# A change to a kernel

A Trainium2 kernel in raw Bass. Each change is traced through the code before it is run; then its result is given, and at the end why.

## The inputs

From the reference program:

~~~python
D_MODEL = 1024
BATCH = 1
SEQ = 512
DEPTH = 1
DEC_BATCH = 8
DEC_SEQ = 8
PAST_LEN = 1024
PAGE_SIZE = 128
HEAD_DIM = 64
MIX_WIDTH = D_MODEL
GROUP_WIDTH = MIX_WIDTH // 4
N_GROUP_HEADS = GROUP_WIDTH // HEAD_DIM
H_RWKV = N_GROUP_HEADS
H_FOX = N_GROUP_HEADS
H_MOBA = N_GROUP_HEADS
H_SB = N_GROUP_HEADS
H_ATT = H_FOX + H_MOBA + H_SB
RWKV_DECAY_RANK = 64
RWKV_A_RANK = 64
RWKV_GATE_RANK = 128
N_RWKV_COLS = 3 * GROUP_WIDTH + RWKV_DECAY_RANK + RWKV_A_RANK + RWKV_GATE_RANK
N_IN = N_RWKV_COLS + 3 * H_ATT * HEAD_DIM + H_FOX
D_FF = 4 * D_MODEL
MOBA_BLOCK = 256
MOBA_TOPK = 3
Q_BLOCK = 128
MOBA_Q_BLOCK = 64
RMS_EPS = 1e-6
RWKV_GN_EPS = 64e-5
RWKV_DECAY_OFFSET = 0.5
FORGET_BIAS = 3.0
POOL_NUM = 5
POOL_DEN = 4
kernel_name = 'hybrid_rwkv7_fox_moba_stickbreaking_step'
~~~

The reference program's inputs, by name, type and shape:

~~~text
x_prompt: float32 [1, 512, 1024]
x_sample: float32 [8, 8, 1024]
cache_kv: float32 [1, 80, 128, 2, 12, 64]
cache_logf: float32 [1, 80, 128, 4]
state_wkv: float32 [1, 8, 4, 64, 64]
state_shift: float32 [1, 8, 1024]
page_table: int32 [8, 8]
attn_norm: float32 [1, 1024]
w_in: float32 [1, 1024, 3332]
rwkv_mu: float32 [1, 1024]
rwkv_w0: float32 [1, 256]
rwkv_w_up: float32 [1, 64, 256]
rwkv_a0: float32 [1, 256]
rwkv_a_up: float32 [1, 64, 256]
rwkv_g_up: float32 [1, 128, 256]
rwkv_k_k: float32 [1, 256]
rwkv_k_a: float32 [1, 256]
rwkv_r_k: float32 [1, 4, 64]
rwkv_gn_w: float32 [1, 256]
rwkv_gn_b: float32 [1, 256]
q_norm: float32 [1, 8, 64]
k_norm: float32 [1, 8, 64]
b_forget: float32 [1, 4]
w_out: float32 [1, 1024, 1024]
mlp_norm: float32 [1, 1024]
w_mlp_up: float32 [1, 1024, 4096]
w_mlp_down: float32 [1, 4096, 1024]
~~~

## The kernel

This version passes the check below. Parts that the changes do not touch are left out, as marked.

~~~python
from contextlib import ExitStack
import numpy as np
import concourse.bass as bass
from concourse import mybir
F32 = mybir.dt.float32
I32 = mybir.dt.int32
F32R = mybir.dt.float32r
ALU = mybir.AluOpType
ACT = mybir.ActivationFunctionType
AX = mybir.AxisListType
D = 1024
SEQ, DB, DT = 512, 8, 8
NS = DB * DT
T = SEQ + NS
PAST, PAGE = 1024, 128
NPG = PAST // PAGE
# ... lines 17 to 22 left out
CH = 64
NCH = T // CH
# ... lines 25 to 31 left out
KEYS = PAST + NS
# ... lines 33 to 38 left out
K_ID, K_ONE, K_CAU, K_STR, K_ID64 = 0, 128, 256, 384, 512
K_IOTA = 576
N_CST = 580
R_SU, R_IU, R_LEV, R_L1, R_L1T, R_BM = 0, 576, 1152, 1472, 1536, 1600
N_RC = 2112
S_MASK, S_HB, S_IOTA, S_QBD = 0, 256, 512, 516
N_SC = S_QBD
NG_B = 4
A_FROM = 23
N_W = 3 * 4096 + 64
N_PC = 64
def constants():
    p = np.arange(128)
    cst = np.zeros((128, N_CST), np.float32)
# ... lines 53 to 59 left out
    rc = np.zeros((128, N_RC), np.float32)
    same = q[:, None] // DT == t[None, :] // DT
    for at, keep in ((R_SU, q[:, None] < t[None, :]), (R_IU, q[:, None] <= t[None, :])):
# ... lines 63 to 75 left out
    for g in range(2):
        for strict in range(2):
            seen = (t[None, :] % DT < r[:, None]) if strict else (t[None, :] % DT <= r[:, None])
            ok = (t[None, :] // DT == 4 * g + owner[:, None]) & seen
            c0 = S_MASK + (2 * g + strict) * 64
            sc[:, c0:c0 + 64] = np.where(ok, 0, NEG)
        for row in range(32):
# ... lines 83 to 88 left out
def build(nc, d, o):
    ctx = ExitStack()
    with ctx:
        def sb(name, shape, dt=F32):
            return ctx.enter_context(nc.sbuf_tensor(name, shape, dt))
        def sem(name):
            return ctx.enter_context(nc.semaphore(name))
        cst = sb("cst", [128, N_CST])
# ... lines 97 to 99 left out
        rc = sb("rc", [128, N_RC])
# ... lines 101 to 108 left out
        with ExitStack() as before:
            W, HM, QK, AR = (before.enter_context(nc.sbuf_tensor(n, shape, F32)) for n, shape in (
# ... lines 111 to 117 left out
        WH = sb("WH", [128, 2, 2048], F32R)
# ... lines 119 to 129 left out
        PS = ctx.enter_context(nc.psum_tensor("PS", [128, 8 * 512], F32))
# ... lines 131 to 139 left out
        def slot(n):
            if n >= 17:
                return Wf[:, 4096 + (n - 17) * 2 * T:4096 + (n - 16) * 2 * T].rearrange("p (a t) -> p a t", a=2)
            return AR[:, n, :].rearrange("p (a t) -> p a t", a=2)
        def chunked(n):
            return slot(n).rearrange("p a (c s) -> p a c s", s=CH)
# ... lines 146 to 188 left out
        S0 = X4[:, 0:1024].rearrange("p (a b i) -> p a b i", a=2, b=DB)
        hexp = X4[:, 1024:2048].rearrange("p (a b i) -> p a b i", a=2, b=DB)
        uexp = AR[:, 7, 0:1024].rearrange("p (a b i) -> p a b i", a=2, b=DB)
# ... lines 192 to 222 left out
        Z = [[ARf[:, at2 + x * KEYS:at2 + (x + 1) * KEYS] for x in range(3)], [Zw[:, 0, :], Zw[:, 1, :], X4[:, 0:KEYS]]]
        T1 = ARf[:, at1:at1 + KEYS]
# ... lines 225 to 239 left out
        G = [usf[:, 1664:2176], rc[:, 1600:2112]]
# ... lines 241 to 244 left out
        def u_form(e, low):
# ... lines 246 to 248 left out
            else:
                at = 8 * SEQ + s * 2048 + 1024 * low
                ap = U[:, at:at + 1024]
# ... lines 252 to 267 left out
        v_step = sem("v_step")
# ... lines 269 to 290 left out
        lact = sem("lact")
        lora_ps = sem("lora_ps")
        lora_ev = sem("lora_ev")
        kksq_ready = sem("kksq_ready")
        hs_ps = sem("hs_ps")
        hs_ev = sem("hs_ev")
        kkstd_ready = sem("kkstd_ready")
        bonus_in = sem("bonus_in")
        exp_in = sem("exp_in")
        exp_out = sem("exp_out")
        ops_ready = sem("ops_ready")
        c_ps = sem("c_ps")
        c_ev = sem("c_ev")
        x_ev = sem("x_ev")
        ltm_ready = sem("ltm_ready")
        masked_ready = sem("masked_ready")
        logf_in = sem("logf_in")
        logf_a = sem("logf_a")
        logf_ready = sem("logf_ready")
        gnstd_ready = sem("gnstd_ready")
        rw_done = sem("rw_done")
        s1_ready = sem("s1_ready")
        lt_ps = sem("lt_ps")
# ... lines 314 to 318 left out
        sums_out = nc.dram_tensor("sums_out", [4, SEQ], F32, kind="Internal").ap()
# ... lines 320 to 394 left out
        QC = 384
        QH = QC // 2
        QW = [QC] * 5 + [QC + 4]
        P_COLS = [(N_RW, QC), (0, QC), (QC, QC), (2 * QC, N_RW - 2 * QC)]
# ... lines 399 to 409 left out
        def part(whole, i, low):
            cols = P_COLS[i][1]
            at = (i % 2) * (N_W // 2 + 32) + (0 if low else 8 * cols)
# ... lines 413 to 456 left out
        FIRST_UP = [(14336, 16384), (4608, 6656)]
        def mlp_place(ring, q):
# ... lines 459 to 461 left out
            at = FIRST_UP[q][int(ring is WH)]
# ... lines 463 to 511 left out
        def orows(name, i, c0, c1):
            t0, nr = TILES[i]
            if i < 4:
                return o[name + "_prompt"][t0:t0 + nr, c0:c1]
            return o[name + "_sample"][:, c0:c1]
        def pair(n, width=2 * 288):
            return PS[:, n * 1024:(n + 1) * 1024].rearrange("p (a t) -> p a t", a=2)[:, :, 0:width // 2]
        def page_at(eng, n):
            return bass.ds(eng.value_load(pt_sb[0:1, n:n + 1], min_val=0, max_val=d["cache_kv"].shape[1] - 1), 1)
        def halves(ap):
            return ap.rearrange("p (a t) -> p a t", a=2)
        STEPS = [(k, a) for k in ("LT", "L", "ArbT", "LkT", "ArkT", "Vt", "KQt", "BEt", "KEt") for a in (0, 1)]
        for lev in range(5):
            STEPS += [(f"{k}{lev}", a) for k in (("W", "dX", "dXT") if lev < 4 else ("W", "dXT")) for a in (0, 1)]
        STEPS += [(k, a) for k in ("T1", "HT", "H", "G", "MT", "N") for a in (0, 1)]
# ... lines 527 to 532 stand in the diff
        def by_act(n):
            return sum(kind in BY_ACT for kind, a in STEPS[:n])
        def evacuated(eng, n):
            if n - by_act(n):
                eng.wait_ge(c_ev, n - by_act(n))
            if by_act(n):
                eng.wait_ge(x_ev, by_act(n))
        UNITS = [(qt, j) for qt in range(3) for j in range(H_ATT // 2)] + [(3, j) for j in (0, 4, 1, 5, 2, 3)]
        NU = len(UNITS)
# ... lines 542 to 548 left out
        NB_G = DB // NG_B
# ... lines 550 to 569 left out
        ACT_ITEMS = items("""
# ... lines 571 to 580 left out
            F0 Zx4 Zx5 T0 At23 Mh0 Mh1 Wo1 Mh2 Mh3 Mh4 Mh5 Mh6 F1 Mh7 T1
# ... lines 582 to 604 left out
        def page_wait(eng, kind, s):
            at = page_slot(kind, s)
            same = [x for x in PAGES[:PAGES.index((kind, s)) + 1] if page_slot(*x) == at]
            eng.wait_ge(in_page[at], 64 * len(same))
        def load_pages(eng, kind, s):
            at = page_slot(kind, s)
# ... lines 611 to 623 left out
            for bb in range(NG_B):
                src = d["cache_kv"][0, homes[bb], :, int(kind == "V"), :, :]
                eng.dma_start(ring4[at][:, bb, :], src.rearrange("n t h c -> (n t) (h c)")).then_inc(in_page[at], 64 // NG_B)
# ... lines 627 to 637 left out
        def _(sp):
            for i, (t0, nr) in enumerate(TILES):
                sp.dma_start(xin[0:nr, i, :], xrows(i)).then_inc(in_x[i], 16)
                if i == 0:
                    sp.dma_start(cst[:, :], d["cst"]).then_inc(in_cst, 16)
                    sp.dma_start(prm[:, :], d["prm"]).then_inc(in_prm, 16)
                elif i == 1:
                    c0, cols = P_COLS[0]
                    for n, k in enumerate(P_PARTS):
                        sp.dma_start(piece_raw(0)[:, k, :], w_in[:, k, c0:c0 + cols]).then_inc(in_wp[n], 16)
            def load_piece(i):
                if i >= 2:
                    sp.wait_ge(*piece_used(i - 2))
                c0, cols = P_COLS[i]
                sp.dma_start(piece_raw(i), w_in[:, :, c0:c0 + cols]).then_inc(in_w[i % 2], 16)
# ... lines 653 to 666 left out
            sp.dma_start(rc[:, 0:RC_KEPT], d["rc"][:, 0:RC_KEPT]).then_inc(in_rc, 16)
# ... lines 668 to 672 left out
            sp.dma_start(knorm, d["k_norm"].rearrange("l h d -> l (h d)").to_broadcast([128, 512])).then_inc(in_kn, 16)
# ... lines 674 to 676 left out
            sp.dma_start(rc[:, RC_KEPT:], d["rc"][:, RC_KEPT:]).then_inc(in_rc, 16)
# ... lines 678 to 682 left out
            for h in range(4):
                sp.dma_start(cb[:, h, :], sums_out[h:h + 1, :].to_broadcast([128, SEQ])).then_inc(in_cb, 16)
            sp.wait_ge(in_const, 16 * 2)
            load_forgets(sp, 0, in_lf)
            sp.wait_ge(c_ps, AT["U", 1] + 1)
            load_pages(sp, "K", 0)
            sp.wait_ge(masked_ready, 2)
            sp.dma_start(rc[:, 0:N_SC], d["sc"]).then_inc(in_sc, 16)
            sp.wait_ge(c_ps, AT["Y", 1] + 1)
# ... lines 692 to 729 left out
        def _(pool):
            ADD = ALU.add
# ... lines 732 to 756 left out
            for g in (2, 3):
                pool.wait_ge(qk_normed, 5 * (g + 1))
                for i, (t0, nr) in enumerate(TILES):
                    c0 = (g - 2) * QC
# ... lines 761 to 785 left out
        def _(pe):
            mm, turn = nc.tensor.matmul, nc.tensor.transpose
            pe.wait_ge(in_cst, 16)
            def turn_row(i):
# ... lines 790 to 793 left out
                base = 2048 + (i % 2) * 1024
# ... lines 795 to 876 left out
            def turn_qk(g, tiles):
                for t in tiles:
# ... lines 879 to 887 left out
                    base = turned_bank(r) * 512
# ... lines 889 to 901 left out
            def lora_products(a):
# ... lines 903 to 908 left out
                for hf in range(2):
                    cols = slice(hf * 288, (hf + 1) * 288)
                    if a == 2:
                        for j in range(2):
                            last = mm(pair(2 + j)[:, hf, :], lora[:, 256 + j * 128:256 + (j + 1) * 128], xm[:, 7, cols],
                                      start=True, stop=True)
                        continue
                    for i, rows in enumerate((slice(0, 64), slice(64, 128))):
                        last = mm(pair(2 + i)[:, hf, :], lora[rows, a * 128:(a + 1) * 128], xm[rows, 6, cols],
# ... lines 918 to 928 left out
            for m in range(8):
                last = turn(PS[0:9, 2048 + m * 128:2048 + (m + 1) * 128], pT[:, m, SEQ - 1:T:DT], ident)
            last.then_inc(shift_ps, 1)
            tile(1, 1)
            for a, x in enumerate(((1, 2), (2, 4), (1, 3))):
# ... lines 934 to 953 left out
                turn_qk(g - 1, [4])
                tile(g, 3)
            for t in range(4):
                tile(5, t)
            pe.wait_ge(ops_ready, 1)
            pe.wait_ge(qkv_ev, 30)
            def begin(kind, a, *after):
                n = AT[kind, a]
# ... lines 962 to 1011 stand in the diff
                for c in range(1, 8):
# ... lines 1013 to 1019 stand in the diff
                    mm(PS[:, 512:768], ident, cst[:, 0:256], start=True, stop=True)
                    yield
                pe.wait_ge(masked_ready, 2)
                pe.wait_ge(in_s0, 16)
# ... lines 1024 to 1059 stand in the diff
                        out = pair(AT[kind, a] % 2)
                        for hf in range(2):
                            last = mm(out[:, hf, :], ones_head, slot(src)[:, a, hf * 288:(hf + 1) * 288], start=True, stop=True)
                        last.then_inc(c_ps, 1)
                        yield
            def log_sums(n):
                if n == 1:
                    pe.wait_ge(tr_ev, 20)
                    pe.wait_ge(logf_ready, 1)
# ... lines 1069 to 1071 left out
                    mm(PS[0:32, 2560:2560 + NS], lfx, ident[0:NS, 0:NS], start=True, stop=True).then_inc(lt_ps, 1)
            def scores(u):
# ... lines 1074 to 1082 left out
                for h in range(2):
                    rows = slice(64 * h, 64 * h + 64)
                    last = mm(PS[:, (4 + h) * 512:(4 + h) * 512 + nk], qT[rows, j, qt * 128:(qt + 1) * 128],
                              kT[rows, j, 0:nk], start=True, stop=True)
# ... lines 1087 to 1164 left out
            def times_values(g, j):
# ... lines 1166 to 1176 left out
                for x in range(3):
                    for bb in range(NG_B):
                        rows = slice(32 * bb, 32 * bb + 32)
                        cols = [(x * 256, 256)] if j < NPG or x != 1 else [(256, 128), (384, 128)]
# ... lines 1181 to 1330 left out
            def quad(i):
                r, j = i // 4 + 1, i % 4
                X, Z, Y, B = (quad_bank(i, n) for n in range(4))
                def product(n, moving, bank, start):
                    wH, wL = form(WH, n, r), form(WL, n, r)
                    for k in range(4):
                        last = mm3(PS[:, bank * 512:bank * 512 + 288], (wH[:, k, :], wL[:, k, :]),
                                   (moving[0][:, k, :], moving[1][:, k, :]), start and k == 0, k == 3, skip=not start)
                    last.then_inc(g_ps, 1)
                def plain(jj, a):
# ... lines 1341 to 1438 left out
        def _(act):
            steps = [0]
            def link(ins):
                steps[0] += 1
                ins.then_inc(a_step, 1)
                act.wait_ge(a_step, steps[0])
# ... lines 1445 to 1463 left out
            def first_high(n):
                act.wait_ge(in_wp[n], 16)
                f(piece_hi(0)[:, P_PARTS[n], :], piece_raw(0)[:, P_PARTS[n], :], ACT.Copy).then_inc(g_hi, 1)
            def second_high(n):
                piece_wait(act, 1)
                c = slice(n * 128, (n + 1) * 128)
                f(piece_hi(1)[:, :, c], piece_raw(1)[:, :, c], ACT.Copy).then_inc(g_hi, 1)
            def take_mixed(m):
                act.wait_ge(p_ps, m + 1)
                f(halves(pT[:, m, :]), pair((m + 1) % 3 + 1), ACT.Copy).then_inc(p_ready, 1)
            def take(g, t):
# ... lines 1475 to 1482 left out
                dst = ring[0:nr, g % 2, t, :]
                if g == 5:
                    rows, at = (slice(0, nr), QC) if t < 4 else (slice(64, 64 + NS), QC - QH)
                    f(logf[0:nr, 4 * t:4 * t + 4], PS[rows, bank + at:bank + at + 4], ACT.Copy)
                if t < 4:
                    f(dst, PS[0:nr, bank:bank + QC], ACT.Copy).then_inc(qkv_ev, 1)
                else:
                    f(dst[:, 0:QH], PS[0:nr, bank:bank + QH], ACT.Copy)
                    f(dst[:, QH:QC], PS[64:64 + NS, bank:bank + QC - QH], ACT.Copy).then_inc(qkv_ev, 1)
# ... lines 1492 to 1499 left out
            def deviations(g):
                act.wait_ge(sq_used, max(R_AT[g, t] for t in range(5)) + 1)
                c = g % 2
                f(qrs[:, c:c + 5], qss[:, c:c + 5], ACT.Sqrt, scale=1.0 / HD, bias=eps).then_inc(qstd_ready, 1)
            def take_lora(j):
                act.wait_ge(lora_ps, j // 2 + 1)
                if j < 4:
                    c = (C_W0, C_A0)[j % 2] + j // 2
                    dst = halves(slot((8, 9)[j % 2])[:, j // 2, :])
                    f(dst, pair(2 + j % 2), ACT.Sigmoid, bias=prm[:, c:c + 1]).then_inc(lora_ev, 1)
                else:
                    dst = halves(slot(10)[:, j % 2, :])
                    f(dst, pair(2 + j % 2), ACT.Copy).then_inc(lora_ev, 1)
# ... lines 1513 to 1565 left out
            f(slot(12), slot(12), ACT.Exp, scale=-0.5).then_inc(kkstd_ready, 1)
            act.wait_ge(exp_in, 1)
            for dst, src, sign in ((1, 1, 1.0), (2, 0, 1.0), (3, 0, -1.0), (7, 7, 1.0)):
                f(slot(dst), slot(src), ACT.Exp, scale=sign).then_inc(exp_out, 1)
# ... lines 1570 to 1588 left out
            def take_p(u):
# ... lines 1590 to 1592 left out
                for h in range(2):
                    act.wait_ge(pt_ps, 2 * u + h + 1)
                    bank = turned_at(u) + h
                    f(PTp[:, h, 0:nk], PS[:, bank * 512:bank * 512 + nk], ACT.Copy).then_inc(pt_ev, 1)
# ... lines 1597 to 1615 left out
                act.wait_ge(a_in, u + 1)
                link(f(t1, t1, ACT.Exp))
                f(t1, t1, ACT.Ln, bias=1.0).then_inc(a_mid, 1)
            def take_product(n):
                kind, a = STEPS[n]
                if kind in BY_ACT:
                    dst, scale = BY_ACT[kind]
                    act.wait_ge(c_ps, n + 1)
                    if kind == "GV":
# ... lines 1625 to 1631 stand in the diff
                    act.wait_ge(kt_used, m - 3)
                f(KTr[m % 4], PS[:, KEY_BANK[m] * 512:(KEY_BANK[m] + 1) * 512], ACT.Copy).then_inc(kt_ev, 1)
            def softplus_exp(g):
                act.wait_ge(z_low, g + 1)
                f(T1, T1, ACT.Exp).then_inc(a_step, 1)
                steps[0] += 1
            def softplus_log(g):
                act.wait_ge(a_step, steps[0])
                f(T1, T1, ACT.Ln, bias=1.0).then_inc(z_ln, 1)
# ... lines 1641 to 1656 left out
            def take_result(g):
                act.wait_ge(spv_ps, NJ * (g + 1))
                act.wait_ge(zr_ready, g + 1)
                for x in range(3):
                    src = PS[:, 6 * 512 + x * 256:6 * 512 + (x + 1) * 256]
                    scale = zinv[:, 2 * g + x:2 * g + x + 1] if x < 2 else 1.0
                    f(Ys[:, x * 256:(x + 1) * 256], src, ACT.Copy, scale=scale).then_inc(ys_ready, 1)
            def place_result(g):
                act.wait_ge(yt_ps, g + 1)
                c0 = SEQ + g * NG_B * DT
                src = PS[:, 6 * 512:6 * 512 + 6 * 128].rearrange("p (x k b h q) -> p x k b h q", x=3, k=2, b=NG_B, h=4)
                for k in range(2):
                    for hf in range(2):
                        rows = slice(64 * hf, 64 * hf + 64)
                        dst = mixT[rows, 2 + k:8:2, c0:c0 + NG_B * DT].rearrange("p x (b q) -> p x b q", b=NG_B)
                        f(dst, src[rows, :, k, :, 2 * k + hf, :], ACT.Copy).then_inc(yt_ev, 1)
            def split_out(i):
                act.wait_ge(in_wo[i], 16)
                f(out_hi[i], out_raw[i], ACT.Copy).then_inc(o_hi, 1)
            def split_mix(n):
# ... lines 1677 to 1684 left out
                f(h2H[:, j, 0:SEQ], mixT[:, j, 0:SEQ], ACT.Copy).then_inc(mix_hi, 1)
            for what, i in ACT_ITEMS:
# ... lines 1687 to 1699 left out
                elif what == "G":
                    evacuated(act, len(STEPS))
                    f(slot(14), slot(14), ACT.Exp, scale=-0.5).then_inc(gnstd_ready, 1)
# ... lines 1703 to 1717 left out
            def split_hi(q):
# ... lines 1719 to 1722 left out
                f(mlp_place(WH, q), mlp_place(Wraw, q), ACT.Copy).then_inc(w_hi, 1)
            def half_hi(r, d, h):
# ... lines 1725 to 1727 left out
                f(piece_half(WH, r, d, h), piece_half(Wraw, r, d, h), ACT.Copy).then_inc(w_hi, 1)
            def mix_form_hi(r, d):
# ... lines 1730 to 1736 left out
                f(u_form(e, False), raw_quarter(*MIX_RAW[d]), ACT.Copy).then_inc(m_hi, 1)
            split_out(2)
            split_out(3)
            def square_rows(p):
# ... lines 1741 to 1745 left out
                f(rstd[:, i:i + 1], ssq[:, i:i + 1], ACT.Sqrt, scale=1.0 / D, bias=eps).then_inc(std_ready, 1)
            def split_h2(p):
                t0, nr = TILES[OUT_TILES[p]]
                act.wait_ge(h2_f, p + 1)
                f(h2H[:, :, t0:t0 + nr], h2f[:, p % 2, :, 0:nr], ACT.Copy).then_inc(h_hi, 1)
# ... lines 1751 to 1761 left out
            def square_u(m, row, r):
                f(us_raw[:, m % 2, :], r[:, SEQ:T], ACT.Square)
                f(HL[:, row, 0:NS], r[:, SEQ:T], ACT.Square)
                f(u_raw_rows[:, row, :], r[:, 0:SEQ], ACT.Square).then_inc(u_raw, 1)
# ... lines 1766 to 1778 left out
            def copy_p1(i):
# ... lines 1780 to 1782 left out
                f(P1c, PS[:, quad_bank(i, 0) * 512:quad_bank(i, 0) * 512 + 288], ACT.Copy).then_inc(x_copied, 1)
# ... lines 1784 to 1869 left out
        def _(dve):
            steps = [0]
            def link(ins):
                steps[0] += 1
                ins.then_inc(v_step, 1)
                dve.wait_ge(v_step, steps[0])
# ... lines 1876 to 1878 left out
            MUL, ADD, SUB, MAX, MIN = ALU.mult, ALU.add, ALU.subtract, ALU.max, ALU.min
# ... lines 1880 to 1892 left out
            def take_turned(i):
                t0, nr = TILES[i]
                base = 2048 + (i % 2) * 1024
# ... lines 1896 to 1986 left out
            ts(omka, prm[:, C_KA:C_KA + 2], -1.0, 1.0, MUL, ADD).then_inc(v_step, 1)
            steps[0] += 1
            link(ts(gq, prm[:, C_QN:C_QN + 6], HD ** -0.5, None, MUL))
            def mix(m):
# ... lines 1991 to 1993 left out
                tt(x[:, 1:SEQ], p[:, 0:SEQ - 1], p[:, 1:SEQ], SUB).then_inc(v_step, 1)
                ts(x[:, 0:1], p[:, 0:1], -1.0, None, MUL).then_inc(v_step, 1)
                tt(xs4[:, :, 1:DT], ps4[:, :, 0:DT - 1], ps4[:, :, 1:DT], SUB).then_inc(v_step, 1)
                tt(xs4[:, :, 0:1], shift0[:, m, :].unsqueeze(2), ps4[:, :, 0:1], SUB).then_inc(v_step, 1)
                steps[0] += 4
                dve.wait_ge(v_step, steps[0])
# ... lines 2000 to 2002 left out
                else:
                    ins.then_inc(v_step, 1)
# ... lines 2005 to 2021 left out
            dve.wait_ge(v_step, steps[0])
# ... lines 2023 to 2086 left out
            link(copy(pc[:, :, 0:8], slot(2)[:, :, CH - 1:SEQ:CH]))
            link(copy(pc[:, :, 8:16], slot(2)[:, :, SEQ + DT - 1:T:DT]))
# ... lines 2089 to 2097 left out
            def log_sums(n):
                if n == 0:
                    dve.wait_ge(qkv_ev, 30)
                    lf3 = logf.rearrange("p (t h) -> p t h", h=4)
                    link(tt(lf3, lf3, prm[:, C_BF:C_BF + 4].unsqueeze(1).to_broadcast([128, 5, 4]), ADD))
                    ts(ftmp, logf, -1.0, SP_MAX, MUL, MIN).then_inc(logf_in, 1)
                elif n == 1:
# ... lines 2105 to 2107 left out
                    copy(lfx.rearrange("p (b h) -> p b h", b=DB),
                         logf[0:NS, 16:20].unsqueeze(1).to_broadcast([NS, DB, 4])).then_inc(lfx_ready, 1)
                else:
                    dve.wait_ge(lt_ps, 1)
                    dve.wait_ge(in_s0, 16)
                    link(ts(cT, PS[0:4, 2048:2048 + SEQ], -1.0, None, MUL))
                    nc.vector.tensor_tensor_scan(cT, onec[0:4].to_broadcast([4, SEQ]), cT, 0.0, MUL, ADD).then_inc(cT_ready, 1)
                    dve.wait_ge(in_pc, 16)
                    tt(Call[:, PAST:KEYS], PS[0:32, 2560:2560 + NS], own[0:32], MUL).then_inc(lfn_ready, 1)
                    dve.wait_ge(lfn_ready, 1)
                    causal(0, K_CAU)
            def causal(n, m):
                link(nc.vector.memset(cm[n][:, 0:384], 0.0))
                link(copy(cm[n][:, 384:512], cst[:, m:m + 128]))
            dve.wait_ge(in_rc, 16)
# ... lines 2123 to 2129 stand in the diff
                return rc[:, c0:c0 + 64].unsqueeze(1).to_broadcast([128, n, 64])
            id64 = cst[:, K_ID64:K_ID64 + 64].unsqueeze(1).to_broadcast([128, NCH, 64])
            def rwkv_steps():
                for kind, dst, m in (("LT", 0, R_SU), ("L", 2, None), ("ArbT", 11, R_IU), ("LkT", 7, R_SU), ("ArkT", 12, R_IU)):
                    for a in range(2):
                        src = take(kind, a)
                        if kind == "L":
                            dve.wait_ge(in_rc, 32)
                            link(tt(chunked(dst)[:, a], r3(src), mask64(R_L1), MUL))
                            tt(chunked(dst)[:, a], id64, chunked(dst)[:, a], SUB).then_inc(c_ev, 1)
                            yield
# ... lines 2141 to 2154 stand in the diff
                dve.wait_ge(c_ev, AT["KEt", 1] + 1 - by_act(AT["KEt", 1] + 1))
                for lev in range(5):
                    for a in range(2):
                        if lev < 4:
                            dve.wait_ge(c_ps, AT[f"W{lev}", a] + 1)
                            level_mask(lev + 1, a)
                        yield
                    for k, x in ((("dX", 2), ("dXT", 8)) if lev < 4 else (("dXT", 8),)):
                        for a in range(2):
# ... lines 2164 to 2170 stand in the diff
                    for a in range(2):
                        yield
                for a in range(2):
                    if a == 0:
                        evacuated(dve, AT["G", 1] + 1)
                    link(tt(chunked(2)[:, a, 0:8], cst[:, K_ID64:K_ID64 + 64].unsqueeze(1).to_broadcast([128, 8, 64]),
                            pc[:, a, 0:8].unsqueeze(2).to_broadcast([128, 8, 64]), MUL))
                    src = take("MT", a)
                    tt(chunked(2)[:, a, 0:8], chunked(2)[:, a, 0:8], r3(src)[:, 0:8], ADD).then_inc(c_ev, 1)
                    dve.wait_ge(in_s0, 16)
                    tt(hexp[:, a], chunked(0)[:, a, 8:9, :].to_broadcast([128, DB, 64]),
                       rc[:, R_BM:R_BM + 512].rearrange("p (b t) -> p b t", b=DB), MUL).then_inc(masked_ready, 1)
                    yield
                for a in range(2):
                    copy(slot(3)[:, a, 0:SEQ], take("N", a)[:, 0:SEQ]).then_inc(c_ev, 1)
                    if a == 1:
                        dve.wait_ge(c_ev, AT["N", 1] + 1 - by_act(AT["N", 1] + 1))
                        copy(chunked(5)[:, :, 1, :], chunked(3)[:, :, 0, :]).then_inc(s1_ready, 1)
                    yield
                for c in range(1, 8):
                    n = AT[f"seq{c}", 0]
                    dve.wait_ge(c_ps, n + 1)
                    src = PS[:, (n % 2) * 1024:(n % 2) * 1024 + 128].rearrange("p (a i) -> p a i", a=2)
                    dst = chunked(5)[:, :, c + 1, :] if c < 7 else sfin
                    tt(dst, src, chunked(3)[:, :, c, :], ADD).then_inc(c_ev, 1)
                    yield
                for a in range(2):
                    src = take("U", a)
                    link(copy(slot(9)[:, a, 0:CH], slot(19)[:, a, 0:CH]))
                    tt(slot(9)[:, a, CH:T], src[:, CH:T], slot(19)[:, a, CH:T], ADD).then_inc(c_ev, 1)
                    yield
                for a in range(2):
                    if a == 0:
                        dve.wait_ge(c_ev, AT["U", 1] + 1 - by_act(AT["U", 1] + 1))
                        for a2 in range(2):
                            bm = prm[:, C_BM:C_BM + DB].unsqueeze(2).to_broadcast([128, DB, 64])
                            link(tt(uexp[:, a2], chunked(9)[:, a2, 8:9, :].to_broadcast([128, DB, 64]), bm, MUL))
                            tt(hexp[:, a2], chunked(14)[:, a2, 8:9, :].to_broadcast([128, DB, 64]), bm,
                               MUL).then_inc(masked_ready, 1)
                    yield
                for a in range(2):
                    dve.wait_ge(c_ps, AT["Y", a] + 1)
                    link(tt(S0[:, a], S0[:, a], pc[:, a, 8:16].unsqueeze(2).to_broadcast([128, DB, 64]), MUL))
                    src = take("SS", a)
                    tt(S0[:, a], S0[:, a], src[:, 0:512].rearrange("p (b i) -> p b i", b=DB), ADD).then_inc(c_ev, 1)
                    yield
                for a in range(2):
                    dve.wait_ge(c_ps, AT["GM", a] + 1)
# ... lines 2219 to 2221 left out
                    tt(slot(14)[:, a, :], slot(6)[:, a, :], slot(6)[:, a, :], MUL).then_inc(c_ev, 1)
# ... lines 2223 to 2236 left out
            def front(u):
# ... lines 2238 to 2264 left out
                else:
                    if u == SB_FIRST:
                        causal(1, K_STR)
                    tt(x, z, cm[1][:, 512 - nk:512].unsqueeze(1).to_broadcast([128, 2, nk]), ADD).then_inc(s_ev, 1)
                    dve.wait_ge(s_ev, u + 1)
                    ts(T1p[:, :, 0:nk], x, SP_MAX, None, MIN).then_inc(a_in, 1)
            def mid(u):
# ... lines 2272 to 2280 left out
                ts(nmax[:, c:c + 2].unsqueeze(2), t1[:, :, nk - 1:nk], -1.0, None, MUL).then_inc(sb_in, 1)
# ... lines 2282 to 2296 left out
            def build_queries():
                evacuated(dve, AT["U", 1] + 1)
                link(nc.vector.memset(qbd[:, :, :, :], 0.0))
                for k in range(2):
                    for hf in range(2):
                        rows = slice(64 * hf, 64 * hf + 64)
# ... lines 2303 to 2308 left out
            def sum_forgets():
                dve.wait_ge(in_lf, 8 * DB * NPG)
                dve.wait_ge(in_lfp, 8 * DB * NPG)
                nc.vector.tensor_tensor_scan(Call, onec[0:32].to_broadcast([32, KEYS]), Call, 0.0, MUL, ADD).then_inc(call_ready, 1)
# ... lines 2313 to 2325 left out
            def take_new(g):
                dve.wait_ge(zn_ps, g + 1)
                for x in range(3):
                    c0 = S_MASK + (2 * g + (x == 2)) * 64
# ... lines 2330 to 2563 left out
            def partial_sums(i):
                r, j = i // 4 + 1, i % 4
                X, Z, Y, B = (PS[:, quad_bank(i, n) * 512:quad_bank(i, n) * 512 + 288] for n in range(4))
# ... lines 2567 to 2713 left out
def kernel(**inputs):
# ... lines 2715 to 2717 left out
    cst, rc, sc, pcst = constants()
# ... lines 2719 to 2732 left out
    arrays.update(cst=cst, rc=rc, sc=sc, pcst=pcst, prm=prm)
# ... lines 2734 to 2751 left out
~~~

## The check

Each version is built for the chip and then run in the instruction-level simulator with its race detector on. The run must end, and the outputs must be finite and agree with the reference within bounds. A version can fail by a data race, a semaphore race, a deadlock, NaN or inf, wrong values, a read of memory that it has not written, or a refusal by the build. The simulator fills memory that was never written with NaN and refuses most reads of bytes that still belong to an earlier tile.

## Change 1, to the kernel above

~~~diff
--- before.py
+++ after.py
@@ -527,6 +527,14 @@
         STEPS += [(f"seq{c}", 0) for c in range(1, 8)]
         STEPS += [(k, a) for k in ("U", "Y", "SS", "GM", "GV") for a in (0, 1)]
         AT = {s: n for n, s in enumerate(STEPS)}
+        HALVES = (slice(0, 64), slice(64, 128))
+        CHUNK_0 = 256
+        def exchanged(a, c):
+            return (c >= 4) == (a == 0)
+        def rows_of(h, a, c, inner):
+            return HALVES[h ^ int(inner and exchanged(a, c))]
+        def level_chunks(lev):
+            return NCH if lev < 2 else NCH - 1
         BY_ACT = {"Vt": (14, 1.0), "KQt": (15, 1.0), "BEt": (17, 1.0), "KEt": (18, 1.0), "T1": (9, 1.0),
                   "HT": (0, -1.0), "H": (1, -1.0), "G": (19, -1.0), "Y": (6, 1.0), "GV": (14, 1.0 / HD)}
         BY_ACT.update({f"W{lev}": (5, 1.0) for lev in range(5)})
@@ -962,50 +970,64 @@
                 need = max([AT[x, a] + 1 for x in after] + ([n - 1] if n >= 2 else []), default=0)
                 evacuated(pe, need)
                 return (n % 2) * 1024
-            def per_chunk(base, a, A, B, chunks=range(NCH), start=True, stop=True):
-                for c in chunks:
-                    for h in (slice(0, 64), slice(64, 128)):
-                        last = mm(PS[h, base + c * CH:base + (c + 1) * CH], chunked(A)[h, a, c, :],
-                                  B(h, a, c) if callable(B) else chunked(B)[h, a, c, :], start=start, stop=stop)
+            def product(base, h, a, c, A, B, frm, to, start=True, stop=True, skip=False):
+                rows = rows_of(h, a, c, frm == INNER)
+                out = PS[rows_of(h, a, c, to == INNER), base + CHUNK_0 + c * CH:base + CHUNK_0 + (c + 1) * CH]
+                return mm(out, chunked(A)[rows, a, c, :], eye(rows) if B is None else chunked(B)[rows, a, c, :],
+                          start=start, stop=stop, skip_group_check=skip)
+            def paired(chunks):
+                return sorted(chunks, key=lambda c: (c % 4 + 4 * (c == 8), c))
+            def per_chunk(base, a, A, B, frm, to, chunks=range(NCH)):
+                for c in paired(chunks):
+                    for h in range(2):
+                        last = product(base, h, a, c, A, B, frm, to)
                 return last
-            def eye(h, a, c):
-                return cst[h, K_ID:K_ID + 128][:, h]
+            def eye(rows):
+                return cst[rows, K_ID:K_ID + 128][:, rows]
+            OUTER, INNER = 0, 1
             def rwkv_products():
-                for kind, A, B in (("LT", 8, 1), ("L", 1, 8), ("ArbT", 8, 4), ("LkT", 3, 1), ("ArkT", 3, 4),
-                                   ("Vt", 6, eye), ("KQt", 1, eye), ("BEt", 9, eye), ("KEt", 5, eye)):
+                for kind, A, B, to in (("LT", 8, 1, INNER), ("L", 1, 8, INNER), ("ArbT", 8, 4, INNER), ("LkT", 3, 1, INNER),
+                                       ("ArkT", 3, 4, INNER), ("Vt", 6, None, INNER), ("KQt", 1, None, OUTER),
+                                       ("BEt", 9, None, INNER), ("KEt", 5, None, INNER)):
                     for a in range(2):
                         base = begin(kind, a)
-                        per_chunk(base, a, A, B).then_inc(c_ps, 1)
+                        per_chunk(base, a, A, B, OUTER, to).then_inc(c_ps, 1)
                         yield
                 for lev in range(5):
+                    chunks = range(level_chunks(lev))
                     for a in range(2):
                         base = begin(f"W{lev}", a, "L" if lev == 0 else f"dX{lev - 1}", "KEt")
                         pe.wait_ge(ltm_ready, 2 * lev + a + 1)
-                        per_chunk(base, a, 3, 2).then_inc(c_ps, 1)
+                        per_chunk(base, a, 3, 2, INNER, OUTER, chunks).then_inc(c_ps, 1)
                         yield
                     if lev < 4:
                         for a in range(2):
                             base = begin(f"dX{lev}", a, f"W{lev}")
-                            per_chunk(base, a, 8, 5).then_inc(c_ps, 1)
+                            per_chunk(base, a, 8, 5, OUTER, INNER, chunks).then_inc(c_ps, 1)
                             yield
                     for a in range(2):
                         base = begin(f"dXT{lev}", a, f"W{lev}")
-                        per_chunk(base, a, 5, 8).then_inc(c_ps, 1)
+                        per_chunk(base, a, 5, 8, OUTER, OUTER, chunks).then_inc(c_ps, 1)
                         yield
-                for kind, A, B, after in (("T1", 7, 14, ()), ("HT", 15, 8, ("dXT4",)), ("H", 8, 15, ()), ("G", 8, 9, ("T1",))):
+                for kind, A, B, frm, to, after in (("T1", 7, 14, INNER, OUTER, ()), ("HT", 15, 8, OUTER, OUTER, ("dXT4",)),
+                                                   ("H", 8, 15, OUTER, INNER, ()), ("G", 8, 9, OUTER, INNER, ("T1",))):
                     for a in range(2):
                         base = begin(kind, a, *after)
-                        per_chunk(base, a, A, B).then_inc(c_ps, 1)
+                        per_chunk(base, a, A, B, frm, to).then_inc(c_ps, 1)
                         yield
                 for a in range(2):
                     base = begin("MT", a, "H")
-                    per_chunk(base, a, 1, 17, range(8)).then_inc(c_ps, 1)
+                    per_chunk(base, a, 1, 17, INNER, OUTER, range(8)).then_inc(c_ps, 1)
                     yield
                 for a in range(2):
                     base = begin("N", a, "G")
-                    for c in range(8):
-                        per_chunk(base, a, 18, 14, [c], stop=False)
-                        last = per_chunk(base, a, 17, 19, [c], start=False)
+                    for c in range(4):
+                        for cc in (c, c + 4):
+                            for h in range(2):
+                                product(base, h, a, cc, 18, 14, INNER, OUTER, True, False)
+                        for cc in (c, c + 4):
+                            for h in range(2):
+                                last = product(base, h, a, cc, 17, 19, INNER, OUTER, False, True)
                     last.then_inc(c_ps, 1)
                     yield
                 pe.wait_ge(s1_ready, 1)
@@ -1013,7 +1035,7 @@
                     n = AT[f"seq{c}", 0]
                     evacuated(pe, n)
                     for a in range(2):
-                        for h in (slice(0, 64), slice(64, 128)):
+                        for h in HALVES:
                             last = mm(PS[h, (n % 2) * 1024 + a * 64:(n % 2) * 1024 + (a + 1) * 64],
                                       chunked(2)[h, a, c, :], chunked(5)[h, a, c, :], start=True, stop=True)
                     last.then_inc(c_ps, 1)
@@ -1024,36 +1046,61 @@
                 for a in range(2):
                     base = begin("U", a)
                     evacuated(pe, AT["seq7", 0] + 1)
-                    per_chunk(base, a, 0, 5, range(1, 8))
-                    for h in (slice(0, 64), slice(64, 128)):
-                        for b in range(DB):
-                            last = mm(PS[h, base + 8 * CH:base + 9 * CH], hexp[h, a, b, :], S0[h, a, b, :],
+                    per_chunk(base, a, 0, 5, OUTER, INNER, range(1, 8))
+                    at = base + CHUNK_0 + 8 * CH
+                    for b in range(DB):
+                        for h in range(2):
+                            last = mm(PS[rows_of(h, a, 8, True), at:at + CH], hexp[HALVES[h], a, b, :], S0[HALVES[h], a, b, :],
                                       start=(b == 0), stop=(b == DB - 1))
                     last.then_inc(c_ps, 1)
                     yield
+                def state_part(base, a, c, start):
+                    if 1 <= c < 8:
+                        for h in range(2):
+                            product(base, h, a, c, 5, 4, OUTER, OUTER, start, False, exchanged(a, c))
+                    elif c == 8:
+                        for b in range(DB):
+                            c0 = SEQ + b * DT
+                            for h in HALVES:
+                                mm(PS[h, base + CHUNK_0 + c0:base + CHUNK_0 + c0 + DT], S0[h, a, b, :], slot(4)[h, a, c0:c0 + DT],
+                                   start=False, stop=False, skip_group_check=True)
+                def chunk_part(base, a, c, n, start):
+                    A, B = ((9, 11), (14, 12))[n]
+                    for h in range(2):
+                        last = product(base, h, a, c, A, B, INNER, OUTER, start and n == 0, n == 1, exchanged(a, c))
+                    return last
                 for a in range(2):
                     base = begin("Y", a, "U")
-                    for c in range(NCH):
-                        per_chunk(base, a, 9, 11, [c], stop=False)
-                        if 1 <= c < 8:
-                            per_chunk(base, a, 5, 4, [c], start=False, stop=False)
-                        if c == 8:
-                            for h in (slice(0, 64), slice(64, 128)):
-                                for b in range(DB):
-                                    c0 = SEQ + b * DT
-                                    mm(PS[h, base + c0:base + c0 + DT], S0[h, a, b, :], slot(4)[h, a, c0:c0 + DT],
-                                       start=False, stop=False, skip_group_check=True)
-                        last = per_chunk(base, a, 14, 12, [c], start=False)
+                    swapped = [c for c in range(NCH) if exchanged(a, c)]
+                    plain = [c for c in range(NCH) if not exchanged(a, c)]
+                    for c in swapped:
+                        state_part(base, a, c, c == (4 if a == 0 else 1))
+                    for c in plain[0:2]:
+                        chunk_part(base, a, c, 0, True)
+                        state_part(base, a, c, False)
+                        chunk_part(base, a, c, 1, False)
+                    for i in range(max(len(swapped), len(plain) - 2)):
+                        for n in range(2):
+                            if i + 2 < len(plain):
+                                last = chunk_part(base, a, plain[i + 2], n, True)
+                                if n == 0:
+                                    state_part(base, a, plain[i + 2], False)
+                            if i < len(swapped):
+                                last = chunk_part(base, a, swapped[i], n, False)
                     last.then_inc(c_ps, 1)
                     yield
                 pe.wait_ge(masked_ready, 4)
-                for a in range(2):
-                    base = begin("SS", a)
-                    for h in (slice(0, 64), slice(64, 128)):
-                        mm(PS[h, base:base + 512], chunked(17)[h, a, 8, :], uexp[h, a, :, :], start=True, stop=False)
-                        last = mm(PS[h, base:base + 512], chunked(18)[h, a, 8, :], hexp[h, a, :, :], start=False, stop=True)
-                    last.then_inc(c_ps, 1)
-                    yield
+                bases = [begin("SS", a) for a in range(2)]
+                for n, (A, wide) in enumerate(((17, uexp), (18, hexp))):
+                    for a in range(2):
+                        for h in range(2):
+                            rows = rows_of(h, a, 8, True)
+                            last = mm(PS[HALVES[h], bases[a]:bases[a] + 512], chunked(A)[rows, a, 8, :], wide[rows, a, :, :],
+                                      start=(n == 0), stop=(n == 1))
+                        if n == 1:
+                            last.then_inc(c_ps, 1)
+                yield
+                yield
                 for kind, src, after in (("GM", 6, "Y"), ("GV", 14, "GM")):
                     for a in range(2):
                         begin(kind, a, after)
@@ -1625,7 +1672,9 @@
                         act.wait_ge(c_ev, AT["GM", a] + 1 - by_act(AT["GM", a] + 1))
                         f(halves(slot(dst)[:, a, :]), pair(n % 2), ACT.Ln, scale=scale, bias=gneps).then_inc(x_ev, 1)
                     else:
-                        f(slot(dst)[:, a, :], PS[:, (n % 2) * 1024:(n % 2) * 1024 + T], ACT.Copy, scale=scale).then_inc(x_ev, 1)
+                        cols = level_chunks(int(kind[1:])) * CH if kind[0] == "W" else T
+                        at = (n % 2) * 1024 + CHUNK_0
+                        f(slot(dst)[:, a, 0:cols], PS[:, at:at + cols], ACT.Copy, scale=scale).then_inc(x_ev, 1)
             def take_keys(m):
                 act.wait_ge(kt_ps, m + 1)
                 if m >= 4:
@@ -2123,7 +2172,8 @@
             def take(kind, a):
                 n = AT[kind, a]
                 dve.wait_ge(c_ps, n + 1)
-                return PS[:, (n % 2) * 1024:(n % 2) * 1024 + T]
+                at = (n % 2) * 1024 + (0 if kind == "SS" else CHUNK_0)
+                return PS[:, at:at + T]
             def r3(ap):
                 return ap.rearrange("p (c s) -> p c s", s=CH)
             def mask64(c0, n=NCH):
@@ -2141,14 +2191,25 @@
                         else:
                             tt(slot(dst)[:, a, :], src, rc[:, m:m + T], MUL).then_inc(c_ev, 1)
                             yield
+                def first_inverse(a):
+                    plain, other = (slice(0, 4), slice(4, NCH)) if a == 0 else (slice(4, NCH), slice(0, 4))
+                    tt(chunked(8)[:, a, plain], chunked(0)[:, a, plain], mask64(R_L1T, plain.stop - plain.start),
+                       MUL).then_inc(v_step, 1)
+                    for h in range(2):
+                        here, there = HALVES[h], HALVES[1 - h]
+                        mask = rc[there, R_L1T:R_L1T + 64].unsqueeze(1).to_broadcast([64, other.stop - other.start, 64])
+                        tt(chunked(8)[here, a, other], chunked(0)[there, a, other], mask, MUL).then_inc(v_step, 1)
+                    steps[0] += 3
+                    dve.wait_ge(v_step, steps[0])
+                    link(tt(chunked(8)[:, a], id64, chunked(8)[:, a], SUB))
                 def level_mask(lev, a):
-                    tt(chunked(3)[:, a], chunked(0)[:, a], mask64(R_LEV + 64 * lev), MUL).then_inc(ltm_ready, 1)
+                    n = level_chunks(lev)
+                    tt(chunked(3)[:, a, 0:n], chunked(0)[:, a, 0:n], mask64(R_LEV + 64 * lev, n), MUL).then_inc(ltm_ready, 1)
                 for kind, dst in (("Vt", 14), ("KQt", 15), ("BEt", 17), ("KEt", 18)):
                     for a in range(2):
                         if kind in ("Vt", "KQt"):
                             if kind == "Vt":
-                                link(tt(chunked(8)[:, a], chunked(0)[:, a], mask64(R_L1T), MUL))
-                                link(tt(chunked(8)[:, a], id64, chunked(8)[:, a], SUB))
+                                first_inverse(a)
                             else:
                                 level_mask(0, a)
                         yield
@@ -2164,7 +2225,8 @@
                             src = take(f"{k}{lev}", a)
                             if x == 8 and lev < 4 or x == 2:
                                 dve.wait_ge(c_ps, AT[f"dXT{lev}", a] + 1 if x == 8 else AT[f"dX{lev}", a] + 1)
-                            tt(slot(x)[:, a, :], slot(x)[:, a, :], src, SUB).then_inc(c_ev, 1)
+                            cols = level_chunks(lev) * CH
+                            tt(slot(x)[:, a, 0:cols], slot(x)[:, a, 0:cols], src[:, 0:cols], SUB).then_inc(c_ev, 1)
                             yield
                 dve.wait_ge(c_ev, AT["dXT4", 1] + 1 - by_act(AT["dXT4", 1] + 1))
                 for kind in ("T1", "HT", "H", "G"):
~~~

### Trace

1. Hunks in order.
   - Build scope: `HALVES`, `CHUNK_0 = 256`, `exchanged`, `rows_of`, `level_chunks`.
   - PE: `per_chunk` is rewritten over `product`. Outputs move to `base + 256 + c*64`, every operand has an OUTER or INNER layout, levels 2 to 4 drop chunk 8, and N interleaves chunks c and c+4.
   - PE: seq only renames the halves. U, Y and SS are reordered, and both SS halves are issued in one item.
   - ACT: the copy reads from +256, and W copies fewer columns.
   - DVE: `take` adds 256 except for SS. `first_inverse` builds slot 8, while `level_mask` and the dX/dXT subtractions are shortened.

2. PSUM span. Bases are 0 and 1024. Chunk 0 starts at 256, chunk 3 ends at 512, chunk 4 starts at 512, chunk 8 covers 768:832. No matmul crosses a bank: chunks 0-3 use the pair's first bank and chunks 4-8 its second. At base 1024 the end is 1856, inside bank 3. Bounds hold.

3. Readers of the moved columns. ACT reads `PS[:, at:at + cols]` with `at` including 256, and DVE `take` does likewise. SS writes `bases[a]:bases[a] + 512` and `take("SS")` adds 0. Seq writes and reads `(n % 2) * 1024` with no offset on either side. GM and GV use `pair`, and the GV branch of ACT is unchanged. The DVE line that reads GM is left out.

4. Layout, a=0: chunks 4-8 are exchanged; a=1: chunks 0-3. INNER slots are 0 (LT), 2, 11, 7, 12, 14, 17, 18; KQt in 15 is OUTER. Slot 3 is masked from slot 0, so INNER.
   - W takes 3 and 2 (INNER) into OUTER 5.
   - dX takes 8 and 5 (OUTER) into INNER, subtracted from slot 2. dXT gives OUTER, subtracted from slot 8.
   - T1 takes 7 and 14 INNER into OUTER 9. HT goes OUTER to 0, H INNER to 1, G INNER to 19.
   - MT takes 1 and 17 INNER into OUTER 2, beside the unexchanged `pc`. N takes 18, 14, 17, 19, all INNER, into OUTER 3.
   - U takes 0 and 5 OUTER into INNER, added to slot 19 INNER. Y takes 9, 11, 14, 12 INNER and 5, 4, S0 OUTER.
   Every pairing agrees.

5. Does slot 8 come out OUTER when slot 0 is INNER? For a=0, `plain` is 0:4 and `other` is 4:9. Rows `here` take `chunked(0)[there, ...]` with the mask from `rc[there, ...]`. Both SBUF inputs start in the same quadrant, as the Trainium skill's VectorE page asks; only the output starts elsewhere, and ACT already shifts partitions in `take`. The three increments are matched by `steps[0] += 3` and a wait before the subtraction reads slot 8. Mask rows are assumed equal in both halves; the defining lines are left out, but both heads already share them.

6. Can that write to slot 8 overtake a PE read? LT, L and ArbT read slot 8; `take("ArkT", 1)` waited for a `c_ps` count past all of them. Vt reads 6. The write is ordered.

7. Is chunk 8 finished after level 1? `DT` is 8, so the sample chunk is block diagonal in 8s. The first inverse covers blocks of 2, level 0 gives 4, level 1 gives 8. Level 2 would join different samples, where LT is masked by `same`. Levels 2-4 write 512 columns of PSUM, ACT copies 512, and the subtractions use 512. Nothing reads the unwritten part; slot 8 chunk 8 stays valid for H and G.

8. Y, a=0. `swapped` is 4..8. State part of 4 has start=True, clearing the bits of bank 1's columns per half; 5, 6, 7 and the S0 products have start=False and overwrite where bits are clear. `plain[0:2]` is 0, 1 in the first bank. Then the loop runs i=0..4: 2 and 4, 3 and 5, then 6, 7, 8 alone. Chunk parts of swapped chunks pass start=False, so no later start lands in the bank holding open sums. `last` is chunk 8, n=1.

9. Y, a=1. `swapped` is 0..3. Chunk 0 has no state part; chunk 1 starts and clears the whole first bank, so chunk 0's first write at i=0 overwrites. `plain` is 4..8; each start there comes only after the previous chunk in that bank is complete. The loop runs i=0..3, ending at chunk 3, n=1. The sums are right by the PSUM page's per-column bit rule.

10. Do two row tiles hit one bank and quadrant? OUTER to INNER uses row h to column h in one bank and the crossed tiles in the other. Each bank-quadrant thus has one row tile per step, and a step reusing the pair waits for evacuation. Y changes tile within its swapped bank: state parts are h to h, chunk parts crossed. Between them stand the products of two plain chunks, ten for a=0 (4, then 4+2) and twelve for a=1, on the same diagonal tiles as the state parts, so those parts have streamed out before the crossed ones. The Trainium skill says matmuls start and complete in program order. This is separation by work rather than by semaphore, the thinnest place.

11. N now fills bank 1 when its base is 0, while `mm(PS[:, 512:768], ident, ...)` writes there. That filler follows `pe.wait_ge(s1_ready, 1)` and `evacuated(pe, n)` with n past N, and s1 comes after both N copies. U then waits for seq7's evacuation. The new overlap closes.

12. U chunk 8: for each b, both halves start only at b=0 and end at b=7; `hexp[HALVES[h]]` and S0 are OUTER, and the output row is INNER. DVE adds `src[:, CH:T]`, so unwritten chunk 0 is not read.

13. SS: `begin("SS", 1)` needs steps below n-1, thus through Y1, but not SS0. No self-wait arises. Both halves' `c_ps` increments stay in order, and two yields keep the item count. `masked_ready` 4 covers `uexp` and `hexp`, both INNER from slots 9 and 14, matching `rows_of`. Whether ACT's Y1 copy stands before anything needing PE work between the two SS items rests on left-out item lists; the printed lines show no such cycle.

14. Names: `OUTER, INNER` are assigned before the generator runs `product`. `eye(rows)` gives the diagonal identity block. Transposes use frm OUTER. `skip_group_check` was already accepted.

15. Weighing: layouts, start flags, offsets and counts all close. The riskiest access is Y's crossed write into the bank its diagonal state parts used; the `plain[0:2]` block and in-order matmuls close it. Lesser risks are the earlier Y1 wait and unseen users of columns 576:832. The forecast is a pass.

Verdict before the run: it passes the check (chance of passing: 77 in 100).

### Result

The version failed with a data race.

~~~text
PsumBankConflict: PSUM bank conflict (core 0): PE WRITE(PS) and the earlier PE WRITE(PS) both use PSUM bank 3, partitions 0-31, and nothing orders them: the earlier instruction is PE instruction #2382 and engine PE is only synchronized with PE instructions through #2327. PSUM collision: two Tensor Engine matmuls from different row tiles (stationary operands at SBUF partitions 0 and 64, tiling mode 64x64) write the same PSUM bank quadrant (partitions 0-63 and 0-63) without ordering. The PE array runs different row tiles of one tiling mode concurrently; on trn2 this is NRT error 1004 (PSUM_COLLISION) at 4 or more fp32 columns per matmul and silently wrong sums at 1-2 columns.
Prior Instruction I-5918 :  PE Matmult out=[dt.float32@PS_set+1848:[[4096, 64], [1, 8]]] in=[dt.float32@AR_set+5176:[[18432, 64], [1, 8]], dt.float32@VQ_set+448:[[7680, 64], [1, 64]]] start_tensor_calc=False stop_tensor_calc=False tile_size=(64, 64) tile_position=(0, 0) 
Current Instruction I-5934 :  PE Matmult out=[dt.float32@PS_set+1536:[[4096, 64], [1, 64]]] in=[dt.float32@AR_set+1192576:[[18432, 64], [1, 64]], dt.float32@AR_set+1190272:[[18432, 64], [1, 64]]] start_tensor_calc=False stop_tensor_calc=False tile_size=(64, 64) tile_position=(64, 0) 
~~~

## Trying a fix

Step 10 found this spot and took queue order as enough. At Y, a=0, base 1024, `PS` 1848 is chunk 8, b=7, a diagonal state part from SBUF row 0; 1536 is chunk 4's crossed product from row 64, both in bank 3, partitions 0-63. PE is synchronized only through #2327, before #2382. Y, a=1 repeats it in its first bank. PE must wait on a completion increment of the last swapped state part.

~~~diff
--- before.py
+++ after.py
@@ -304,4 +304,5 @@
         x_ev = sem("x_ev")
         ltm_ready = sem("ltm_ready")
+        y_state = sem("y_state")
         masked_ready = sem("masked_ready")
         logf_in = sem("logf_in")
@@ -1056,13 +1057,15 @@
                     yield
                 def state_part(base, a, c, start):
+                    last = None
                     if 1 <= c < 8:
                         for h in range(2):
-                            product(base, h, a, c, 5, 4, OUTER, OUTER, start, False, exchanged(a, c))
+                            last = product(base, h, a, c, 5, 4, OUTER, OUTER, start, False, exchanged(a, c))
                     elif c == 8:
                         for b in range(DB):
                             c0 = SEQ + b * DT
                             for h in HALVES:
-                                mm(PS[h, base + CHUNK_0 + c0:base + CHUNK_0 + c0 + DT], S0[h, a, b, :], slot(4)[h, a, c0:c0 + DT],
-                                   start=False, stop=False, skip_group_check=True)
+                                last = mm(PS[h, base + CHUNK_0 + c0:base + CHUNK_0 + c0 + DT], S0[h, a, b, :],
+                                          slot(4)[h, a, c0:c0 + DT], start=False, stop=False, skip_group_check=True)
+                    return last
                 def chunk_part(base, a, c, n, start):
                     A, B = ((9, 11), (14, 12))[n]
@@ -1075,9 +1078,11 @@
                     plain = [c for c in range(NCH) if not exchanged(a, c)]
                     for c in swapped:
-                        state_part(base, a, c, c == (4 if a == 0 else 1))
+                        last = state_part(base, a, c, c == (4 if a == 0 else 1))
+                    last.then_inc(y_state, 1)
                     for c in plain[0:2]:
                         chunk_part(base, a, c, 0, True)
                         state_part(base, a, c, False)
                         chunk_part(base, a, c, 1, False)
+                    pe.wait_ge(y_state, a + 1)
                     for i in range(max(len(swapped), len(plain) - 2)):
                         for n in range(2):
~~~

The last swapped state part is chunk 8 for a=0 and chunk 3 for a=1, so each pass has one increment, and the waits for 1 and 2 precede every crossed product. Matmuls complete in order, so both halves are covered. The plain bank stays diagonal, and sums, flags and `c_ps` counts are unchanged. The new semaphore should fit. What remains is a fault hidden behind this one, chiefly SS0 now waiting for the Y1 copy against left-out item lists. Chance of passing: 84 in 100.

The patched version passed the check.

The run confirms that the reported conflict is gone and that both `Y` passes meet the check; the patched version was not run on a chip. The patch cures the fault: the last swapped state product must complete before any crossed one is issued. No run tested either pass's wait alone. Its wait also holds back the first four plain-bank products of chunk 2 or 6, which do not need it; a wait just before `chunk_part(base, a, swapped[i], n, False)` would spare them.

## Why change 1 failed

The deciding rule, in the message and on the Trainium skill's PSUM page: different row tiles of one tiling mode must not write one bank and quadrant at the same time, and software must order them. Before the change, each output half in `Y` came from its own row tile.

The hazard is real on trn2, error 1004 at this width. Whether it strikes across fourteen intervening products was not run on a chip.

The trace in hindsight. Step 10 went wrong. It found the very place, then closed it with "This is separation by work rather than by semaphore, the thinnest place". Program order was taken as synchronization, without testing it against the PSUM page, which leaves row tiles sharing a bank to software. Listing the waits in `Y` would have shown it: `begin("Y", a, "U")` stands before the state parts, and in the failing version nothing waits again before `chunk_part(base, a, swapped[i], n, False)`.

Its distances were also short. Ten for a=0 and twelve for a=1 leave out chunk 2's four products and chunk 6's four, issued before the first crossed product: fourteen and sixteen. More work in between supplies no wait, so the verdict stays the same.

Step 15 repeated the false closure by naming `plain[0:2]` and in-order matmuls as the protection. Steps 8 and 9, on start flags and accumulation bits, stand, except that the "bank 1" of step 8 holds only as the second bank of the pair: with base 1024 it is bank 3. They answer a different question from row tile ordering. The earlier Y1 wait, a lesser risk in step 15, caused no deadlock in the patched version.

To carry over. When a change lets matmuls from different row tiles of one tiling mode write one PSUM bank and quadrant, whether or not they accumulate, look for a completion wait or an explicit drain between the two row tiles; issue order and intervening matmuls do not count as either.
